# Transformer layers with block attention, gated linear attention, MLP, mLSTM and convolution

A Trainium2 kernel in Tile, and a series of changes to it. Each change is traced through the code, then its result is given.

The kernel streams packed weights from DRAM in chunks through three `raw` slots. `part` splits each piece outside `_NATIVE` into a rounded `hi` on ACT and a remainder `lo` on DVE, with four slots for each, and PE multiplies them with activations split the same way. `manual_schedule` keeps PE and ACT in code order, while other ready work may be reordered. Attention, convolution and parts of the norms and gates are written as generators in channels A, B and C, which `pump` steps along beside the main projections. The framework derives the semaphores from tile accesses, and a slot is reused only after every reader of the earlier tile has finished.

## The inputs

The reference program's inputs, by name, type and shape:

~~~text
x: float32 [1, 256, 1024]
norm1_g: float32 [1, 1024]
w_in: float32 [1, 1024, 6672]
moba_q_norm_g: float32 [1, 64]
moba_k_norm_g: float32 [1, 64]
t5_bias: float32 [32, 8]
gla_gate_up: float32 [1, 16, 512]
gla_gate_bias: float32 [1, 512]
gla_out_norm_g: float32 [1, 256]
w_branch_moba: float32 [1, 512, 1024]
w_branch_gla: float32 [1, 1024, 1024]
w_out: float32 [1, 1024, 1024]
norm2_g: float32 [1, 1024]
w_up: float32 [1, 1024, 4096]
w_down: float32 [1, 4096, 1024]
positions_2: int32 [1, 256]
even_g_pre_2: float32 [1, 1024]
even_g_post_2: float32 [1, 1024]
even_w_in_2: float32 [1, 1024, 7184]
even_b_gate_2: float32 [1, 16]
even_conv_w_2: float32 [1, 31, 1024]
even_conv_b_2: float32 [1, 1024]
even_gn_g_2: float32 [1, 1024]
even_gn_b_2: float32 [1, 1024]
even_hn_g_2: float32 [1, 1024]
even_w_out_2: float32 [1, 2048, 1024]
odd_g_pre_2: float32 [1, 1024]
odd_g_post_2: float32 [1, 1024]
odd_w_in_2: float32 [1, 1024, 2752]
odd_g_q_2: float32 [1, 384]
odd_w_uq_2: float32 [1, 384, 1536]
odd_g_kv_2: float32 [1, 256]
odd_w_ukv_2: float32 [1, 256, 2048]
odd_w_fd_2: float32 [1, 512, 512]
odd_w_out_2: float32 [1, 1536, 1024]
~~~

## The kernel

This version passes the check below. Parts that the changes do not touch are left out, as marked.

~~~python
import math
from contextlib import ExitStack
import numpy as np
import concourse.bass as bass
import concourse.tile as tile
from concourse import mybir
from concourse._compat import with_exitstack
F32 = mybir.dt.float32
F32R = mybir.dt.float32r
I32 = mybir.dt.int32
AF = mybir.ActivationFunctionType
ALU = mybir.AluOpType
AX = mybir.AxisListType
PSUM = bass.MemoryType.PSUM
DRAM = bass.MemoryType.DRAM
P = 128
S = 256
D = 1024
KD = D // P
CHUNK_COLS = 2048
SUB = 1024
LEAD = 2
TAPS = (1.5, 4)
_TR = str.maketrans({c: "_" for c in "(),' "})
EPS = 1e-6
LN_EPS = 1e-5
NEG = -1.0e30
def _weight_specs():
    specs = {}
    def add(key, src, cols, ktiles, cuts=None):
        cols = np.asarray(cols, dtype=np.int64)
        ktiles = list(ktiles)
        groups = [cols[i:i + 512] for i in range(0, len(cols), 512)]
        for gi, g in enumerate(groups):
            per = max(1, min(len(ktiles), CHUNK_COLS // len(g)))
            at = (cuts or list(range(0, len(ktiles), per))) + [len(ktiles)]
            for ci, (k0, k1) in enumerate(zip(at[:-1], at[1:])):
                specs[(key, gi, ci)] = (src, ktiles[k0:k1], g)
    r = np.arange
    add("moba_q", "w_in", r(0, 512), range(8), cuts=[0, 1, 2, 4])
    add("moba_k", "w_in", r(512, 1024), range(8))
    add("moba_v", "w_in", r(1024, 1536), range(8))
    add("gla_low", "w_in", r(3584, 3600), range(8))
    add("gla_q", "w_in", r(1536, 2048), range(8))
    add("gla_k", "w_in", r(2048, 2560), range(8))
    add("gla_v", "w_in", r(2560, 3584), range(8))
    add("gla_g", "w_in", r(3600, 4624), range(8))
    add("gate_m", "w_in", r(4624, 5648), range(8))
    add("gate_g", "w_in", r(5648, 6672), range(8))
    add("br_m", "w_branch_moba", r(1024), range(4))
    add("br_g", "w_branch_gla", r(1024), range(8))
# ... lines 52 to 71 left out
    add("e_za", even, r(2048, 3072), range(8))
    add("e_out", "even_w_out_2", r(1024), list(range(8, 16)) + list(range(8)))
    odd = "odd_w_in_2"
    kr = np.concatenate([640 + r(64), 640 + r(64)])
# ... lines 76 to 85 left out
    add("o_fd", "odd_w_fd_2", r(512), range(4))
    add("o_out", "odd_w_out_2", r(1024), [8, 9, 10, 11] + list(range(8)))
    off = {}
    n = 0
    for key, (src, kts, g) in specs.items():
        off[key] = (n, len(kts), len(g))
        n += P * len(kts) * len(g)
    return specs, off, n
_SPECS, _OFF, _NW = _weight_specs()
_MAIN = (
    [("moba_q", 0), ("moba_k", 0), ("moba_v", 0), ("gla_q", 0), ("gla_k", 0), ("gla_low", 0),
     ("gla_v", 0), ("gla_v", 1), ("gla_g", 0), ("gla_g", 1), ("gate_m", 0), ("gate_m", 1),
     ("br_m", 0), ("br_m", 1), ("gate_g", 0), ("gate_g", 1), ("br_g", 0), ("br_g", 1),
# ... lines 99 to 109 left out
_NATIVE = {("e_q", 0), ("e_k", 0), ("e_o", 0), ("e_o", 1), ("e_zb", 0)}
def _stream():
    chunks, subs, of = [], [], {}
    for key, gi in _MAIN:
        ci = 0
        k = 0
        of[(key, gi)] = []
        while (key, gi, ci) in _OFF:
            o, nk, n = _OFF[(key, gi, ci)]
            chunks.append((key, gi, ci, o, nk, n))
            per = max(1, SUB // n)
            for k0 in range(0, nk, per):
                m = min(per, nk - k0)
                of[(key, gi)].append(len(subs))
                subs.append((len(chunks) - 1, k0, m, n, k + k0, (key, gi) in _NATIVE))
            k += nk
            ci += 1
    assert len(chunks) == len(_OFF)
    return chunks, subs, of
_CHUNKS, _SUBS, _SUBOF = _stream()
_VECS = [
    ("norm1_g", 8), ("norm2_g", 8), ("moba_q_norm_g", 1), ("moba_k_norm_g", 1),
    ("gla_out_norm_g", 2), ("even_g_pre_2", 8), ("even_g_post_2", 8),
    ("even_conv_b_2", 8), ("even_gn_g_2", 8), ("even_gn_b_2", 8),
    ("even_hn_g_2", 8), ("odd_g_pre_2", 8), ("odd_g_post_2", 8), ("odd_g_q_2", 3),
    ("odd_g_kv_2", 2), ("bgate", 2), ("even_conv_w_2", 248),
]
_VOFF = {}
_NV = 0
for _n, _c in _VECS:
    _VOFF[_n] = (_NV, _c)
    _NV += _c
_NV0 = _VOFF["even_conv_w_2"][0]
def _t5_onehot():
    d = np.arange(S)
    large = 16 + (np.log(np.maximum(d, 1).astype(np.float32) / np.float32(16))
                  / np.float32(math.log(128 / 16)) * np.float32(16)).astype(np.int32)
    large = np.minimum(large, 31)
    bucket = np.where(d < 16, d, large)
    oh = np.zeros((P, 512), np.float32)
    for j in range(512):
        dist = 256 - j
        if 0 <= dist < S:
            oh[bucket[dist], j] = 1.0
        elif dist < 0:
            oh[32, j] = 1.0
    return oh
def _constants():
# ... lines 158 to 185 left out
    iv[:, 0] = np.tile(inv, 4)
    iv[:, 1] = np.tile(np.concatenate([-np.ones(32), np.ones(32)]), 2)
    c["inv"] = iv
    return c
_CONST = _constants()
_CNAMES = list(_CONST)
_COFF = {}
_NC = 0
# ... lines 194 to 196 left out
def _pack(inp):
    w = np.empty(_NW, np.float32)
    cache = {}
    for key, (src, kts, cols) in _SPECS.items():
        if src not in cache:
            cache[src] = np.asarray(inp[src])[0]
        a = cache[src]
        o, nk, n = _OFF[key]
        blk = np.zeros((P, nk, n), np.float32)
        ok = cols >= 0
        for j, kt in enumerate(kts):
            blk[:, j, ok] = a[kt * P:(kt + 1) * P][:, cols[ok]]
        w[o:o + P * nk * n] = blk.reshape(-1)
    v = np.zeros((P, _NV), np.float32)
    def put(name, arr):
        o, c = _VOFF[name]
        v[:, o:o + c] = arr
    for name, c in _VECS:
        if name in ("even_conv_w_2", "bgate", "moba_q_norm_g", "moba_k_norm_g"):
            continue
        put(name, np.asarray(inp[name]).reshape(c, P).T)
    for name in ("moba_q_norm_g", "moba_k_norm_g"):
        put(name, np.tile(np.asarray(inp[name]).reshape(64), 2)[:, None])
    cw = np.asarray(inp["even_conv_w_2"])[0]
    put("even_conv_w_2", cw.reshape(31, 8, P).transpose(2, 1, 0).reshape(P, 248))
    bg = np.asarray(inp["even_b_gate_2"])[0]
    bp = np.zeros((P, 2), np.float32)
# ... lines 224 to 226 left out
    bp[32:36, 1] = bg[12:16]
    put("bgate", bp)
    up = np.zeros((P, 512), np.float32)
    up[0:16] = np.asarray(inp["gla_gate_up"])[0]
# ... lines 231 to 234 left out
    x = np.asarray(inp["x"])[0]
    xt = np.ascontiguousarray(x.T.reshape(KD, P, S).transpose(1, 0, 2)).reshape(P, KD * S)
    pos = np.ascontiguousarray(np.asarray(inp["positions_2"]).astype(np.int32).reshape(1, S))
    return {
        "x": xt, "w": w, "vec": v, "up": up, "t5": t5, "pos": pos,
        "cst": np.concatenate([_CONST[n] for n in _CNAMES], 1),
    }
@with_exitstack
def tile_block(ctx: ExitStack, tc: tile.TileContext, x, w, vec, up, t5, pos, cst, out, dbg=None, upto=99):
    nc = tc.nc
    PE, DVE, POOL = nc.tensor, nc.vector, nc.gpsimd
    ctx.enter_context(tc.manual_schedule(engines={mybir.EngineType.PE, mybir.EngineType.Activation}))
    class Act:
        state = None
        copy = staticmethod(nc.scalar.copy)
        dma_start = staticmethod(nc.scalar.dma_start)
        def activation(self, o, i, fn, **kw):
            if fn in (AF.Exp, AF.Ln):
                if self.state != "ln_exp":
                    nc.scalar.preload_act_table_set("natural_log_exp_and_others")
                    self.state = "ln_exp"
            elif fn in (AF.Silu, AF.Sigmoid, AF.Sin):
                self.state = fn
            return nc.scalar.activation(o, i, fn, **kw)
    ACT = Act()
    cp = ctx.enter_context(tc.tile_pool(name="cp", bufs=1))
    wraw = ctx.enter_context(tc.tile_pool(name="wraw", bufs=3))
    whi = ctx.enter_context(tc.tile_pool(name="whi", bufs=4))
    wlo = ctx.enter_context(tc.tile_pool(name="wlo", bufs=4))
    xp = ctx.enter_context(tc.tile_pool(name="xp", bufs=1))
    rp = ctx.enter_context(tc.tile_pool(name="rp", bufs=2))
    pmm = ctx.enter_context(tc.tile_pool(name="pmm", bufs=4, space=PSUM))
    pat = ctx.enter_context(tc.tile_pool(name="pat", bufs=1, space=PSUM))
    dram = ctx.enter_context(tc.tile_pool(name="dram", bufs=1, space=DRAM))
    def dump(name, ap):
        if dbg and name in dbg:
            nc.sync.dma_start(dbg[name], ap)
    def f(ap):
        return ap.bitcast(F32)
    raws = {}
    parts = {}
    def load(c):
        if c in raws or c >= len(_CHUNKS):
            return
        key, gi, ci, o, nk, n = _CHUNKS[c]
        nm = "_".join(str(v) for v in (key, gi, ci)).translate(_TR)
        t = wraw.tile([P, nk, n], F32, tag="raw", name=f"wr_{nm}")
        nc.sync.dma_start(t, w[o:o + P * nk * n].rearrange("(p k n) -> p k n", k=nk, n=n))
        raws[c] = (t, nm)
    def part(i):
        if i in parts or i >= len(_SUBS):
            return
        c, k0, m, n, _, native = _SUBS[i]
        load(c)
        t, nm = raws[c]
        src = t[:, k0:k0 + m]
        if native:
            parts[i] = (src, None)
            return
        hi = whi.tile([P, m, n], F32R, tag="hi", name=f"wh_{nm}_{k0}")
        lo = wlo.tile([P, m, n], F32R, tag="lo", name=f"wl_{nm}_{k0}")
        ACT.copy(hi, src)
        DVE.tensor_sub(lo, src, f(hi))
        parts[i] = (hi, lo)
    def ahead(i):
        for k in range(i, min(i + LEAD + 1, len(_SUBS))):
            part(k)
        if i + LEAD + 2 < len(_SUBS):
            load(_SUBS[i + LEAD + 2][0])
    chans = {"A": [], "B": [], "C": []}
    rest = {"A": 0, "B": 0, "C": 0}
    def add(ch, gen, soon=False):
        chans[ch].insert(min(1, len(chans[ch])) if soon else len(chans[ch]), gen)
    def step(ch):
        if rest[ch] > 0:
            rest[ch] -= 1
            return
        q = chans[ch]
        while q:
            try:
                n = next(q[0])
                rest[ch] = (2 if n is None else n) - 1
                return
            except StopIteration:
                q.pop(0)
    taps = [0.0]
    def pump(t=1.5):
        step("A")
        step("B")
        taps[0] += t
        while taps[0] >= 1:
            taps[0] -= 1
            step("C")
    def drain(*names):
        for ch in names or chans:
            while chans[ch]:
                step(ch)
    def until(flags, key):
        while key not in flags:
            assert any(chans.values()), key
            pump()
    def side(ch, w_, name, shape=None):
        return pat.tile(shape or [P, 2, S], F32, tag=w_ + ch, name=name)
    main_at = [0]
    def begin(key, gi):
        assert _MAIN[main_at[0]] == (key, gi), (_MAIN[main_at[0]], key, gi)
        main_at[0] += 1
    def lin_f(key, gi, X, banks, first=True, m=P, Xf=None):
        begin(key, gi)
        sl = _SUBOF[(key, gi)]
# ... lines 345 to 382 left out
    def kl(h, l):
        return lambda k: (h[:, k], l[:, k])
    def mm2(name):
        return [pmm.tile([P, 2, S], F32, tag="mm", name=f"{name}{i}") for i in range(2)]
    def mm2t(name):
        return [pmm.tile([P, 512], F32, tag="mm", name=f"{name}{i}") for i in range(2)]
    def bc2(r, n=2):
        return r[:, None, :].to_broadcast([P, n, r.shape[-1]])
    def rsqrt(ps, n, eps_col, eps, shape, pool, tag, name, eng=None):
        eng = eng or DVE
        scale = 1.0 / n
        e = pool.tile(shape, F32, tag=tag + "e", name=f"{name}_e")
        ACT.activation(e, ps, AF.Ln, bias=eps_col, scale=scale)
        ACT.activation(e, e, AF.Exp, scale=-0.5)
        t = pool.tile(shape, F32, tag=tag + "t", name=f"{name}_t")
        eng.tensor_mul(t, e, e)
        DVE.scalar_tensor_tensor(t, ps, eps / scale, t, op0=ALU.add, op1=ALU.mult)
        DVE.tensor_scalar(t, t, -0.5 * scale, 1.5, op0=ALU.mult, op1=ALU.add)
        eng.tensor_mul(e, e, t)
        return e
    def split(hi, lo, src, eng=None):
        ACT.copy(hi, src)
        (eng or DVE).tensor_sub(lo, src, f(hi))
    cols = cp.tile([P, 4], F32, name="cols")
    POOL.memset(cols[:, 0:1], EPS)
    POOL.memset(cols[:, 1:2], 1.0)
    POOL.memset(cols[:, 2:3], LN_EPS)
    c_eps, c_one, c_lneps = cols[:, 0:1], cols[:, 1:2], cols[:, 2:3]
    ACT.activation(cols[:, 3:4], c_one, AF.Ln)
    xt = xp.tile([P, KD, S], F32, tag="h", name="xt")
    xv = x.rearrange("p (k s) -> p k s", s=S)
    vt = cp.tile([P, _NV], F32, name="vt")
    nc.scalar.dma_start(vt[:, 0:_NV0], vec[:, 0:_NV0])
    for c, (k0, k1) in enumerate(((0, 1), (1, 2), (2, 4))):
        nc.sync.dma_start(xt[:, k0:k1], xv[:, k0:k1])
        load(c)
    nc.sync.dma_start(xt[:, 4:6], xv[:, 4:6])
    nc.sync.dma_start(xt[:, 6:8], xv[:, 6:8])
    def vcol(name, j):
        o, _ = _VOFF[name]
        return vt[:, o + j:o + j + 1]
    def cload(pool, name, **kw):
        o, n = _COFF[name]
        t = pool.tile([P, n], F32, name=f"c_{name}", **kw)
        nc.sync.dma_start(t, cst[:, o:o + n])
        return t
    ones = cp.tile([P, P], F32, name="ones")
    POOL.memset(ones, 1.0)
    def new_x(name):
        Xh = xp.tile([P, KD, S], F32R, tag="Xh", name=f"{name}h")
        Xl = xp.tile([P, KD, S], F32R, tag="Xl", name=f"{name}l")
        return Xh, Xl
    def squares(sq, src, j):
        sl = slice(2 * j, 2 * j + 2)
        ACT.activation(sq[:, sl], src[:, sl], AF.Square)
        if j:
            DVE.tensor_add(sq[:, 0:2], sq[:, 0:2], sq[:, sl])
    def prep_k(X, src, gname, k):
        g = vcol(gname, k)
        ACT.activation(X[0][:, k], src[:, k], AF.Copy, scale=g)
        DVE.scalar_tensor_tensor(X[1][:, k], src[:, k], g, f(X[0][:, k]), op0=ALU.mult, op1=ALU.subtract)
    def prep(X, src, gname, sq, j):
        prep_k(X, src, gname, 2 * j)
        prep_k(X, src, gname, 2 * j + 1)
        if sq is not None:
            squares(sq, src, j)
    def spread(o, r):
        PE.matmul(o, lhsT=r.to_broadcast([P, P]) if r.shape[-1] == 1 else r, rhs=ident, start=True, stop=True)
    def sums(o, tiles, first=True, last=True):
        for i, t in enumerate(tiles):
            for th in range(2):
                PE.matmul(o[th], lhsT=t[:, th * P:th * P + P], rhs=ones[:, 0:2],
                          start=(first and i == 0), stop=(last and i == len(tiles) - 1))
    def gen_r(ch, tiles, n, name, res, col=False, wait=2, pool=rp, tag="R"):
        for _ in range(wait):
            yield
        ps = side(ch, "x", f"{name}_ss", [P, S])
        for i, t in enumerate(tiles):
            PE.matmul(ps, lhsT=ones, rhs=t, start=(i == 0), stop=(i == len(tiles) - 1))
        yield
        R = rsqrt(ps, n, c_eps, EPS, [P, S], pool, tag, name)
        res["R"] = R
        yield 2
        if col:
# ... lines 467 to 470 left out
            rc = rp.tile([P, 4], F32, tag="rc", name=f"{name}_rc")
            DVE.tensor_copy(rc, pc)
            res["rc"] = rc
    with ExitStack() as b1:
        p1 = b1.enter_context(tc.tile_pool(name="p1", bufs=1))
        tp = b1.enter_context(tc.tile_pool(name="tp1", bufs=2))
        def t2(name):
            return tp.tile([P, 2, S], F32, tag="t2", name=name, bufs=6)
        sq1 = p1.tile([P, KD, S], F32, tag="big", name="sq1")
        X1 = new_x("X1")
        for k in range(KD):
            prep_k(X1, xt, "norm1_g", k)
            if k < 4:
                part(k)
        for j in range(4):
            squares(sq1, xt, j)
        nc.scalar.dma_start(vt[:, _NV0:], vec[:, _NV0:])
        ident = cload(cp, "ident")
        bd64 = cload(p1, "bd64")
        upw = tp.tile([P, 512], F32, tag="t2", name="upw", bufs=6)
        nc.sync.dma_start(upw, up)
        r1 = {}
        add("A", gen_r("A", [sq1[:, 0], sq1[:, 1]], D, "X1", r1, col=True))
        BT = p1.tile([P, 8, 384], F32, tag="BT", name="BT")
        qz = p1.tile([P, 8, S], F32, tag="qz", name="qz")
        POOL.memset(qz, 0.0)
        kn = p1.tile([P, 4, S], F32, name="kn")
        def gen_t5(ch):
            oh = cload(tp, "onehot", tag="t2", bufs=6)
            t5t = p1.tile([P, 8], F32, name="t5t")
            nc.sync.dma_start(t5t, t5)
            yield
            yield
# ... lines 504 to 506 left out
            us = tp.tile([8, 512], F32, tag="t2", name="us", bufs=6)
            DVE.tensor_copy(us, pu)
            ud = dram.tile([8, 512], F32, name="ud")
# ... lines 510 to 517 left out
        gq8 = p1.tile([P, 1], F32, name="gq8")
        POOL.tensor_scalar(gq8, vcol("moba_q_norm_g", 0), 0.125, None, op0=ALU.mult)
        def gen_qk(ch, which, src):
            sq = []
# ... lines 522 to 531 left out
            for j in range(2):
                rq = rsqrt(ms[j], 1, c_eps, EPS, [P, 2, S], tp, "nq", f"rq{which}{j}")
                if which == "q":
                    for hh in range(2):
                        rows = slice(64 * hh, 64 * hh + 64)
                        dst = qz[rows, 4 * j:4 * j + 4].rearrange("p (a b) s -> p a b s", b=2)[:, :, hh, ::-1]
                        DVE.scalar_tensor_tensor(dst, src[j][rows], gq8[rows], rq[rows], op0=ALU.mult, op1=ALU.mult)
                else:
                    DVE.scalar_tensor_tensor(kn[:, 2 * j:2 * j + 2], src[j], vcol("moba_k_norm_g", 0), rq,
                                             op0=ALU.mult, op1=ALU.mult)
                yield
            yield
        XX = kl(*X1)
# ... lines 545 to 557 left out
        vm = p1.tile([P, 2, 512], F32, name="vm")
# ... lines 559 to 562 left out
        for th in range(2):
            ACT.activation(vm[:, th], b[th], AF.Copy, scale=rc1[:, 2 * th:2 * th + 1])
        ymh = p1.tile([P, 4, S], F32R, name="ymh")
        yml = p1.tile([P, 4, S], F32R, name="yml")
        done = {}
        def gen_moba(ch, j):
            po = None
            for hh in range(2):
                h = 2 * j + hh
# ... lines 572 to 575 left out
                st = tp.tile([P, 384], F32, tag="st", name=f"st{h}")
                DVE.tensor_add(st, sc, BT[:, h])
                nm = tp.tile([P, 4], F32, tag="nm", name=f"nm{h}")
# ... lines 579 to 581 left out
                pt = tp.tile([P, 384], F32, tag="pt", name=f"pt{h}")
                ACT.activation(pt[:, 0:128], st[:, 0:128], AF.Exp, bias=nm[:, 0:1], scale=1.0, accum_out=nm[:, 2:3])
                ACT.activation(pt[:, 128:384], st[:, 128:384], AF.Exp, bias=nm[:, 1:2], scale=1.0, accum_out=nm[:, 3:4])
                yield 1
                rs = tp.tile([P, 2], F32, tag="rs", name=f"rs{h}")
                DVE.reciprocal(rs, nm[:, 2:4])
                DVE.tensor_scalar(pt[:, 0:128], pt[:, 0:128], rs[:, 0:1], None, op0=ALU.mult)
                DVE.tensor_scalar(pt[:, 128:384], pt[:, 128:384], rs[:, 1:2], None, op0=ALU.mult)
                yield 1
                tr = side(ch, "x", f"tr{h}", [P, 384])
# ... lines 592 to 594 left out
                pT = tp.tile([P, 384], F32, tag="pT", name=f"pT{h}")
# ... lines 596 to 610 left out
        g3 = p1.tile([P, 3, 4, S], F32, tag="g3", name="g3")
        qd, kd, ki = g3[:, 0], g3[:, 1], g3[:, 2]
        for key, dst, sc_ in (("gla_q", qd, 128.0 ** -0.5), ("gla_k", kd, 1.0)):
            b = mm2(key)
            lin_f(key, 0, XX, b)
            for j in range(2):
                DVE.scalar_tensor_tensor(dst[:, 2 * j:2 * j + 2], b[j], sc_, bc2(R1), op0=ALU.mult, op1=ALU.mult)
        glow = p1.tile([P, S], F32, name="glow")
        POOL.memset(glow, 0.0)
        POOL.memset(glow[32:33], 1.0)
        b = [pmm.tile([P, 2, S], F32, tag="mm", name="glow_b")]
        lin_f("gla_low", 0, XX, b, m=16)
        DVE.tensor_mul(glow[0:16], b[0][0:16, 0, :], R1[0:16])
        rst = p1.tile([P, 2, S], F32, name="rst")
        POOL.memset(rst, 1.0)
        POOL.memset(rst.rearrange("p a (c t) -> p (a c) t", t=64)[:, :, 0:1], 0.0)
        eb = p1.tile([P, 4, S], F32, name="eb")
        kx = p1.tile([P, 4, P], F32, name="kx")
        qx = p1.tile([P, 4, P], F32, name="qx")
        def gen_gate(ch):
# ... lines 631 to 637 left out
            for j in range(2):
                z = zs[j]
                az = t2(f"az{j}")
                ACT.activation(az, z, AF.Abs)
                ACT.activation(az, az, AF.Exp, scale=-1.0)
                ACT.activation(az, az, AF.Ln, bias=c_one, scale=1.0)
                yield 1
                la = t2(f"la{j}")
                DVE.scalar_tensor_tensor(la, z, 0.0, az, op0=ALU.min, op1=ALU.subtract)
                sl = slice(2 * j, 2 * j + 2)
                bs = t2(f"bs{j}")
                DVE.tensor_tensor_scan(bs.rearrange("p a s -> p (a s)"), rst.rearrange("p a s -> p (a s)"),
                                       la.rearrange("p a s -> p (a s)"), 0.0, op0=ALU.mult, op1=ALU.add)
                yield 1
                ACT.activation(eb[:, sl], bs, AF.Exp, scale=1.0 / 16)
                POOL.tensor_mul(qd[:, sl], qd[:, sl], eb[:, sl])
                yield 1
                ei = t2(f"ei{j}")
                ACT.activation(ei, bs, AF.Exp, scale=-1.0 / 16)
                POOL.tensor_mul(ki[:, sl], kd[:, sl], ei)
                bv = bs.rearrange("p a (c t) -> p (a c) t", t=64)
                ed = t2(f"ed{j}")
                DVE.tensor_sub(ed.rearrange("p a (c t) -> p (a c) t", t=64),
                               bv[:, :, 63:64].to_broadcast([P, 8, 64]), bv)
                ACT.activation(ed, ed, AF.Exp, scale=1.0 / 16)
                POOL.tensor_mul(kd[:, sl], kd[:, sl], ed)
                yield
# ... lines 665 to 671 left out
        gv = p1.tile([P, 2, D], F32, name="gv")
        for gi in range(2):
            b = mm2t(f"gvb{gi}")
            lin_t("gla_v", gi, XX, b)
            for th in range(2):
                ACT.activation(gv[:, th, gi * 512:gi * 512 + 512], b[th], AF.Copy, scale=rc1[:, 2 * th:2 * th + 1])
        yg = p1.tile([P, KD, S], F32, tag="big", name="yg")
        def gen_gla(ch, h):
# ... lines 680 to 686 left out
            sT = tp.tile([P, 384], F32, tag="st", name=f"gsT{h}")
# ... lines 688 to 702 left out
            for dv in range(2):
                DVE.scalar_tensor_tensor(yg[:, 2 * h + dv], po[:, dv], vcol("gla_out_norm_g", dv), rg["R"], op0=ALU.mult, op1=ALU.mult)
            done[("g", h)] = 1
            yield 1
        for h in range(4):
            add("AB"[h % 2], gen_gla("AB"[h % 2], h))
        def gate(key, gname, func, tag):
            g = p1.tile([P, KD, S], F32, tag=tag, name=gname)
            for gi in range(2):
                b = mm2(f"{gname}{gi}")
                lin_f(key, gi, XX, b)
                for j in range(2):
                    DVE.tensor_mul(g[:, 4 * gi + 2 * j:4 * gi + 2 * j + 2], b[j], bc2(R1))
                ACT.activation(g[:, 4 * gi:4 * gi + 4], g[:, 4 * gi:4 * gi + 4], func)
            return g
# ... lines 718 to 737 left out
        Mh = p1.tile([P, KD, S], F32R, tag="BT", name="Mh")
        Ml = p1.tile([P, KD, S], F32R, tag="g3", name="Ml")
        for gi in range(2):
            b = mm2(f"brg{gi}")
            lin_f("br_g", gi, kl(ygh, ygl), b)
            for j in range(2):
# ... lines 744 to 746 left out
                split(Mh[:, sl], Ml[:, sl], gm[:, sl])
        h1 = xt
        sq2 = p1.tile([P, KD, S], F32, tag="big", name="sq2")
        X2 = new_x("X2")
        for gi in range(2):
            b = mm2(f"o1{gi}")
            lin_f("out1", gi, kl(Mh, Ml), b)
            for j in range(2):
                sl = slice(4 * gi + 2 * j, 4 * gi + 2 * j + 2)
                DVE.tensor_add(h1[:, sl], b[j], xt[:, sl])
                prep(X2, h1, "norm2_g", sq2, 2 * gi + j)
        r2 = {}
        add("A", gen_r("A", [sq2[:, 0], sq2[:, 1]], D, "X2", r2))
        dump("h1", h1)
        XX = kl(*X2)
# ... lines 762 to 768 left out
    xfp = bx.enter_context(tc.tile_pool(name="xfp", bufs=1))
    with ExitStack() as b2:
        p2 = b2.enter_context(tc.tile_pool(name="p2", bufs=1))
        tp = b2.enter_context(tc.tile_pool(name="tp2", bufs=3))
        acc = [pat.tile([P, 2, S], F32, tag=t, name=f"acc{t}") for t in ("xA", "yA", "xB", "yB")]
        hid = []
        def up_q(q):
            uh = tp.tile([P, KD, S], F32R, tag="uh", name=f"uh{q}", bufs=2)
            ul = tp.tile([P, KD, S], F32R, tag="ul", name=f"ul{q}", bufs=2)
            for gi in range(2):
# ... lines 779 to 783 left out
                for j in range(2):
                    sl = slice(4 * gi + 2 * j, 4 * gi + 2 * j + 2)
                    t = tp.tile([P, 2, S], F32, tag="ut", name=f"ut{q}{gi}{j}")
                    DVE.scalar_tensor_tensor(t, b[j], 0.0, bc2(R2), op0=ALU.max, op1=ALU.mult)
                    DVE.tensor_mul(t, t, t)
                    split(uh[:, sl], ul[:, sl], t)
            hid.append((uh, ul))
        def down_q(q, gi):
            lin_f(("down", q), gi, kl(*hid[q]), acc[2 * gi:2 * gi + 2], first=(q == 0))
# ... lines 793 to 803 left out
        pi = p2.tile([P, S], I32, name="pi")
        nc.gpsimd.dma_start(pi, pos.to_broadcast([P, S]))
        cosT = cp.tile([P, S], F32, name="cosT")
        sinT = cp.tile([P, S], F32, name="sinT")
        ang = tp.tile([P, S], F32, tag="rot", name="ang")
        kk = tp.tile([P, S], F32, tag="rot", name="kk")
        DVE.tensor_copy(ang, pi)
        DVE.tensor_scalar(ang, ang, iv[:, 0:1], None, op0=ALU.mult)
        magic = 1.5 * 2.0 ** 23
        DVE.tensor_scalar(kk, ang, 1.0 / (2 * math.pi), magic, op0=ALU.mult, op1=ALU.add)
        DVE.tensor_scalar(kk, kk, magic, None, op0=ALU.subtract)
        c1 = 6.28125
        c2 = 0.0019350051879882812
        c3 = 2 * math.pi - c1 - c2
        for c in (c1, c2, c3):
            DVE.scalar_tensor_tensor(ang, kk, -c, ang, op0=ALU.mult, op1=ALU.add)
        pif = 3.1415925
        DVE.tensor_scalar(ang, ang, pif, -pif, op0=ALU.min, op1=ALU.max)
        hp = p2.tile([P, 1], F32, name="hp")
        POOL.memset(hp, math.pi / 2)
        ACT.activation(sinT, ang, AF.Sin)
        ACT.activation(ang, ang, AF.Abs)
        ACT.activation(cosT, ang, AF.Sin, bias=hp, scale=-1.0)
        DVE.tensor_scalar(sinT, sinT, iv[:, 1:2], None, op0=ALU.mult)
        h2 = h1
        sq3 = p2.tile([P, KD, S], F32, name="sq3")
        xn = xfp.tile([P, KD, S], F32, name="xn")
        X3 = new_x("X3")
        for gi in range(2):
            down_q(3, gi)
            for j in range(2):
                jj = 2 * gi + j
                sl = slice(2 * jj, 2 * jj + 2)
                DVE.tensor_add(h2[:, sl], acc[jj], h1[:, sl])
                prep(X3, h2, "even_g_pre_2", sq3, jj)
        dump("h2", h2)
        r3 = {}
        def gen_xn(ch):
            yield from gen_r(ch, [sq3[:, 0], sq3[:, 1]], D, "X3", r3)
            for k in range(KD):
                DVE.scalar_tensor_tensor(xn[:, k], h2[:, k], vcol("even_g_pre_2", k), r3["R"], op0=ALU.mult, op1=ALU.mult)
                if k % 4 == 3:
                    yield
# ... lines 847 to 855 left out
        XX = kl(*X3)
        XF = lambda k: xn[:, k]
# ... lines 858 to 861 left out
    with ExitStack() as b3:
        p3 = b3.enter_context(tc.tile_pool(name="p3", bufs=1))
        tp = b3.enter_context(tc.tile_pool(name="tp3", bufs=2))
        def t2(name):
            return tp.tile([P, 2, S], F32, tag="t2", name=name, bufs=4)
        cent = cload(p3, "cent")
        sel = cload(p3, "sel").rearrange("p (j m) -> p j m", m=P)
        UP = S + 30
        u = p3.tile([P, KD, UP], F32, name="u")
        POOL.memset(u[:, :, 0:15], 0.0)
        POOL.memset(u[:, :, 15 + S:UP], 0.0)
        ca = p3.tile([P, KD, S], F32, name="ca")
# ... lines 874 to 901 left out
        def gen_conv(j):
            for tap in range(31):
                for i in (2 * j, 2 * j + 1):
                    wc = vcol("even_conv_w_2", i * 31 + tap)
                    src = u[:, i, tap:tap + S]
                    if tap == 0:
                        ACT.activation(ca[:, i], src, AF.Identity, bias=vcol("even_conv_b_2", i), scale=wc)
                    else:
                        DVE.scalar_tensor_tensor(ca[:, i], src, wc, ca[:, i], op0=ALU.mult, op1=ALU.add)
                    yield 1
            add("AB"[j % 2], gen_gln("AB"[j % 2], j), soon=True)
# ... lines 913 to 932 left out
        rows = p3.tile([P, 3, S], F32, name="rows")
        POOL.memset(rows, 0.0)
        G, Mr, EM = rows[:, 0], rows[:, 1], rows[:, 2]
        gc = p3.tile([P, 4, 64], F32, name="gc")
        ones256 = p3.tile([P, S], F32, name="ones256")
        POOL.memset(ones256, 1.0)
        b = [pmm.tile([P, 2, S], F32, tag="mm", name="egate")]
        lin_f("e_gate", 0, XX, b, Xf=XF)
        gp = b[0][:, 0]
        def gen_gates(ch):
            ig = tp.tile([64, S], F32, tag="row", name="ig", bufs=4)
            fz = tp.tile([64, S], F32, tag="row", name="fz", bufs=4)
            fl = tp.tile([64, S], F32, tag="row", name="fl", bufs=4)
            FC = tp.tile([64, S], F32, tag="row", name="FC", bufs=4)
# ... lines 947 to 973 left out
        qk = p3.tile([P, 2, 4, S], F32, name="qk")
# ... lines 975 to 979 left out
        v = p3.tile([P, 2, 4, 258], F32, name="v")
# ... lines 981 to 986 left out
        hm = p3.tile([P, 2, 4, S], F32, tag="hm", name="hm")
        hs = p3.tile([P, 8], F32, name="hs")
        mdone = {}
        def gen_mlstm(ch, h):
# ... lines 991 to 994 left out
            ss = tp.tile([P, 2, S], F32, tag="ss", name=f"ess{h}")
            ACT.copy(ss, sc)
            for d in range(2):
# ... lines 998 to 1003 left out
                sT = tp.tile([P, 384], F32, tag="sT", name=f"sT{h}{d}")
# ... lines 1005 to 1025 left out
                for th in range(2):
                    nb = nbs[th]
                    dd = tp.tile([P, 1], F32, tag="dd", name=f"dd{h}{d}{th}", bufs=4)
# ... lines 1029 to 1035 left out
            for th in range(2):
                junk = tp.tile([P, S], F32, tag="junk", name=f"junk{h}{th}", bufs=1)
# ... lines 1038 to 1047 left out
        def gate3(key, gname, func, tag, mid=None):
            g = p3.tile([P, KD, S], F32, tag=tag, name=gname)
            for gi in range(2):
                b = mm2(f"{gname}{gi}")
                lin_f(key, gi, XX, b, Xf=XF)
                for j in range(2):
                    ACT.activation(g[:, 4 * gi + 2 * j:4 * gi + 2 * j + 2], b[j], func)
                if mid:
                    mid(g, gi)
            return g
        so = gate3("e_o", "so", AF.Sigmoid, "so")
        def mid_z(g, gi):
            for j in (2 * gi, 2 * gi + 1):
                sl = slice(2 * j, 2 * j + 2)
                POOL.tensor_mul(so[:, sl], so[:, sl], g[:, sl])
        sz = gate3("e_zb", "sz", AF.Silu, "sz", mid_z)
        ybh = p3.tile([P, KD, S], F32R, name="ybh")
        ybl = p3.tile([P, KD, S], F32R, name="ybl")
# ... lines 1066 to 1084 left out
        def gen_ya(ch, j):
            while j not in gdone:
                yield 1
            sl = slice(2 * j, 2 * j + 2)
            for k in (2 * j, 2 * j + 1):
                ACT.activation(ca[:, k], ca[:, k], AF.Silu, bias=vcol("even_gn_b_2", k), scale=vcol("even_gn_g_2", k))
            DVE.tensor_mul(ca[:, sl], ca[:, sl], za[:, sl])
            yield 1
            split(yah[:, sl], yal[:, sl], ca[:, sl])
            ydone[8 + 2 * j] = ydone[9 + 2 * j] = 1
            yield 1
        for j in range(4):
            add("AB"[j % 2], gen_ya("AB"[j % 2], j))
        def Y3(k):
            until(ydone, k)
            return (ybh[:, k], ybl[:, k]) if k < 8 else (yah[:, k - 8], yal[:, k - 8])
        def post_tiles(gi, b, gname, yt, sq):
            for j in range(2):
                ACT.activation(sq[:, 4 * gi + 2 * j:4 * gi + 2 * j + 2], b[j], AF.Square)
            for j in range(2):
                for i in range(2):
                    k = 4 * gi + 2 * j + i
                    DVE.tensor_scalar(yt[:, k], b[j][:, i], vcol(gname, k), None, op0=ALU.mult)
            if gi == 0:
                POOL.tensor_add(sq[:, 0:2], sq[:, 0:2], sq[:, 2:4])
                POOL.tensor_add(sq[:, 0:1], sq[:, 0:1], sq[:, 1:2])
        def gen_post(sq, name, res):
            res["ps"] = [side("A", "x", f"{name}_s0", [P, 2]), side("A", "y", f"{name}_s1", [P, 2])]
            yield
            yield
            sums(res["ps"], [sq[:, 0]], last=False)
        def post_r(sq, name, res):
            ps = res["ps"]
            sums(ps, [sq[:, k] for k in range(4, 8)], first=False)
            rc = [rsqrt(ps[th][:, 0:1], D, c_eps, EPS, [P, 1], rp, f"rp{th}", f"{name}_r{th}") for th in range(2)]
            pb = side("B", "x", f"{name}_pb", [P, S])
            for th in range(2):
                spread(pb[:, th * P:th * P + P], rc[th])
            return pb
        sq3b = p3.tile([P, KD, S], F32, tag="so", name="sq3b")
        yt3 = p3.tile([P, KD, S], F32, tag="hm", name="yt3")
# ... lines 1126 to 1132 left out
        R = post_r(sq3b, "n3", pr)
# ... lines 1134 to 1145 left out
        XX = kl(*X4)
# ... lines 1147 to 1152 left out
    with ExitStack() as b4:
        p4 = b4.enter_context(tc.tile_pool(name="p4", bufs=1))
        tp = b4.enter_context(tc.tile_pool(name="tp4", bufs=2))
        def t2(name):
            return tp.tile([P, 2, S], F32, tag="t2", name=name, bufs=6)
# ... lines 1158 to 1160 left out
        cq = p4.tile([P, 5, S], F32, name="cq")
        kU = p4.tile([P, S], F32, name="kU")
        ch = p4.tile([P, 5, S], F32R, name="ch")
        cl = p4.tile([P, 5, S], F32R, name="cl")
        sqc = p4.tile([P, 5, S], F32, name="sqc")
        def lat(k0, k1):
            for k in range(k0, k1):
                g = vcol("odd_g_q_2", k) if k < 3 else vcol("odd_g_kv_2", k - 3)
                ACT.activation(ch[:, k], cq[:, k], AF.Copy, scale=g)
                DVE.scalar_tensor_tensor(cl[:, k], cq[:, k], g, f(ch[:, k]), op0=ALU.mult, op1=ALU.subtract)
            ACT.activation(sqc[:, k0:k1], cq[:, k0:k1], AF.Square)
# ... lines 1172 to 1174 left out
        b = [pmm.tile([P, 2, S], F32, tag="mm", name="oc1")]
# ... lines 1176 to 1180 left out
        krot = p4.tile([P, S], F32, name="krot")
        def gen_rq(ch_, nm, k0, k1, n):
            rk[nm] = {}
            yield from gen_r(ch_, [sqc[:, k] for k in range(k0, k1)], n, nm, rk[nm], col=(nm == "rkv"), wait=1, pool=p4, tag=nm)
            rk[nm + "R"] = rk[nm]["R"]
            yield
            if nm == "rq":
                pv = side(ch_, "y", "kV", [P, S])
                PE.matmul(pv, lhsT=perm, rhs=kU, start=True, stop=True)
                yield
                DVE.tensor_mul(krot, pv, sinT)
                DVE.tensor_mul(kU, kU, cosT)
                DVE.tensor_add(krot, krot, kU)
        add("A", gen_rq("A", "rq", 0, 3, 384))
        add("B", gen_rq("B", "rkv", 3, 5, 256))
        fi = p4.tile([P, 4, S], F32, name="fi")
# ... lines 1197 to 1200 left out
        frh = p4.tile([P, 4, S], F32R, name="frh")
        frl = p4.tile([P, 4, S], F32R, name="frl")
# ... lines 1203 to 1225 left out
        qn = p4.tile([P, KD, S], F32, tag="qn", name="qn")
        kn4 = p4.tile([P, KD, S], F32, tag="kn", name="kn4")
        qz4 = p4.tile([P, KD, S], F32, tag="qz", name="qz4")
        POOL.memset(qz4, 0.0)
        v4 = p4.tile([P, 2, D], F32, name="v4")
        CQ = lambda k: (ch[:, k], cl[:, k])
        CKV = lambda k: (ch[:, 3 + k], cl[:, 3 + k])
# ... lines 1233 to 1240 left out
        def gen_rope(ch_, j):
            pv = side(ch_, "x", f"qV{j}")
            PE.matmul(pv, lhsT=perm, rhs=qU[j], start=True, stop=True)
            yield
            qV = t2(f"qVs{j}")
            DVE.tensor_mul(qV, pv, bc2(sinT))
            POOL.tensor_mul(qU[j], qU[j], bc2(cosT))
            for hh in range(2):
                rw = slice(64 * hh, 64 * hh + 64)
                dst = qz4[rw, 4 * j:4 * j + 4].rearrange("p (a b) s -> p a b s", b=2)[:, :, hh]
                DVE.tensor_add(dst, qU[j][rw], qV[rw])
            yield
# ... lines 1253 to 1256 left out
        yc = p4.tile([P, KD, S], F32, tag="yc", name="yc")
        zc = p4.tile([P, KD, S], F32, tag="zc", name="zc")
        ych, ycl = None, None
        def gen_attn(ch_, h):
# ... lines 1261 to 1266 left out
            nm = tp.tile([P, 4], F32, tag="nm", name=f"onm{h}")
# ... lines 1268 to 1273 left out
            rs = tp.tile([P, 2], F32, tag="rs", name=f"ors{h}")
# ... lines 1275 to 1292 left out
        for gi, (key0, key1) in enumerate((("o_uq", "o_kn"), ("o_uq", "o_kn"))):
# ... lines 1294 to 1307 left out
            for h in range(4 * gi, 4 * gi + 4):
                add("AB"[h % 2], gen_attn("AB"[h % 2], h))
        def evac4(g, k0, b):
            for j in range(2):
                DVE.tensor_mul(g[:, k0 + 2 * j:k0 + 2 * j + 2], b[j], bc2(R4))
            ACT.activation(g[:, k0:k0 + 4], g[:, k0:k0 + 4], AF.Silu)
        zd = p4.tile([P, 4, S], F32, name="zd")
# ... lines 1315 to 1322 left out
        ydh = p4.tile([P, 4, S], F32R, name="ydh")
        ydl = p4.tile([P, 4, S], F32R, name="ydl")
# ... lines 1325 to 1335 left out
        def gen_y4(ch_, j):
            while ("h", 2 * j) not in odone or ("h", 2 * j + 1) not in odone:
                yield 1
            sl = slice(2 * j, 2 * j + 2)
            DVE.tensor_mul(yc[:, sl], yc[:, sl], zc[:, sl])
            yield 1
            split(ych[:, sl], ycl[:, sl], yc[:, sl])
            ysplit[j] = 1
            yield 1
        for j in range(4):
            add("A", gen_y4("A", j))
        def Y4(k):
            if k < 4:
                return ydh[:, k], ydl[:, k]
            until(ysplit, (k - 4) // 2)
            return ych[:, k - 4], ycl[:, k - 4]
        sq4b = p4.tile([P, KD, S], F32, tag="kn", name="sq4b")
        yt4 = p4.tile([P, KD, S], F32, tag="qn", name="yt4")
# ... lines 1354 to 1360 left out
        R = post_r(sq4b, "n4", pr)
# ... lines 1362 to 1366 left out
_INS = ["x", "w", "vec", "up", "t5", "pos", "cst"]
def kernel(**inputs):
# ... lines 1369 to 1374 left out
    for name in _INS:
        a = np.ascontiguousarray(packed[name])
        arrays[f"in_{name}_dram"] = a
        args.append(nc.dram_tensor(f"in_{name}_dram", a.shape, mybir.dt.from_np(a.dtype), kind="ExternalInput").ap())
    args.append(nc.dram_tensor("out_0_dram", (P, KD, S), F32, kind="ExternalOutput").ap())
# ... lines 1380 to 1385 left out
~~~

## The check

Each version is built for the chip and then run in the instruction-level simulator with its race detector on. The run must end, and the outputs must be finite and agree with the reference within bounds. A version can fail by a data race (a PSUM bank conflict among them), a semaphore race, a deadlock, NaN or inf, wrong values, a read of memory that it has not written, or a refusal by the build. The simulator fills memory that was never written with NaN and refuses most reads of bytes that still belong to an earlier tile. Tile gives a tile its slot at its first write; tiles of one tag take their slots in the order in which the code first writes them, while other ready work may be reordered; a deadlock over slots is found when the kernel is built.

## Change 1, to the kernel above

~~~diff
--- before.py
+++ after.py
@@ -412,12 +412,11 @@
     xt = xp.tile([P, KD, S], F32, tag="h", name="xt")
     xv = x.rearrange("p (k s) -> p k s", s=S)
     vt = cp.tile([P, _NV], F32, name="vt")
-    nc.scalar.dma_start(vt[:, 0:_NV0], vec[:, 0:_NV0])
-    for c, (k0, k1) in enumerate(((0, 1), (1, 2), (2, 4))):
-        nc.sync.dma_start(xt[:, k0:k1], xv[:, k0:k1])
-        load(c)
-    nc.sync.dma_start(xt[:, 4:6], xv[:, 4:6])
-    nc.sync.dma_start(xt[:, 6:8], xv[:, 6:8])
+    nc.scalar.dma_start(vt, vec)
+    nc.sync.dma_start(xt[:, 0:2], xv[:, 0:2])
+    load(0)
+    for j in range(1, 4):
+        nc.sync.dma_start(xt[:, 2 * j:2 * j + 2], xv[:, 2 * j:2 * j + 2])
     def vcol(name, j):
         o, _ = _VOFF[name]
         return vt[:, o + j:o + j + 1]
~~~

The change loads `vt` whole in one DMA, brings `xt` in by four two-slice pieces, and issues `load(0)` alone up front, while the later DMA into `vt[:, _NV0:]` stays. Two things are to be checked: whether that second write of `vt[:, _NV0:]` is ordered against every access to those columns, and whether each later chunk still reaches its `raw` slot before `part` reads it.

`nc.scalar.dma_start(vt, vec)` writes columns 0 to 338. The counts in `_VECS` before `even_conv_w_2` sum to `_NV0` = 91, so the DMA after `squares` rewrites 91 to 338 with the same values. The Trainium skill's page on DMA says that a shared queue does not order the writes of two DMAs; the tracked write-after-write makes the second wait for the first's completion. `vcol("norm1_g", k)` reads only columns 0 to 7 before it, and `gen_conv`, written after it, waits for it. The columns are ordered.

`load(0)` fills one of three `raw` slots. `part` calls `load(c)` before `t, nm = raws[c]`, so `part(1)` and `part(2)` bring chunks 1 and 2 into the other two. Chunk 3, loaded by `part(3)`, takes chunk 0's slot. Chunk 0 has one k tile, read only by `part(0)`'s `ACT.copy` and `DVE.tensor_sub`, which wait for no matmul, only for loads, the ACT work ahead of them and the first of four `hi` and `lo` slots. Each copy follows its own load, so this place holds too.

Verdict: it passes the check.

Result: the version passed the check.

## Change 2, on top of change 1

~~~diff
--- before.py
+++ after.py
@@ -27,17 +27,16 @@
 NEG = -1.0e30
 def _weight_specs():
     specs = {}
-    def add(key, src, cols, ktiles, cuts=None):
+    def add(key, src, cols, ktiles):
         cols = np.asarray(cols, dtype=np.int64)
         ktiles = list(ktiles)
         groups = [cols[i:i + 512] for i in range(0, len(cols), 512)]
         for gi, g in enumerate(groups):
             per = max(1, min(len(ktiles), CHUNK_COLS // len(g)))
-            at = (cuts or list(range(0, len(ktiles), per))) + [len(ktiles)]
-            for ci, (k0, k1) in enumerate(zip(at[:-1], at[1:])):
-                specs[(key, gi, ci)] = (src, ktiles[k0:k1], g)
+            for ci, k0 in enumerate(range(0, len(ktiles), per)):
+                specs[(key, gi, ci)] = (src, ktiles[k0:k0 + per], g)
     r = np.arange
-    add("moba_q", "w_in", r(0, 512), range(8), cuts=[0, 1, 2, 4])
+    add("moba_q", "w_in", r(0, 512), range(8))
     add("moba_k", "w_in", r(512, 1024), range(8))
     add("moba_v", "w_in", r(1024, 1536), range(8))
     add("gla_low", "w_in", r(3584, 3600), range(8))
@@ -139,7 +138,6 @@
 for _n, _c in _VECS:
     _VOFF[_n] = (_NV, _c)
     _NV += _c
-_NV0 = _VOFF["even_conv_w_2"][0]
 def _t5_onehot():
     d = np.arange(S)
     large = 16 + (np.log(np.maximum(d, 1).astype(np.float32) / np.float32(16))
@@ -436,13 +434,12 @@
         ACT.activation(sq[:, sl], src[:, sl], AF.Square)
         if j:
             DVE.tensor_add(sq[:, 0:2], sq[:, 0:2], sq[:, sl])
-    def prep_k(X, src, gname, k):
-        g = vcol(gname, k)
-        ACT.activation(X[0][:, k], src[:, k], AF.Copy, scale=g)
-        DVE.scalar_tensor_tensor(X[1][:, k], src[:, k], g, f(X[0][:, k]), op0=ALU.mult, op1=ALU.subtract)
     def prep(X, src, gname, sq, j):
-        prep_k(X, src, gname, 2 * j)
-        prep_k(X, src, gname, 2 * j + 1)
+        Xh, Xl = X
+        for k in (2 * j, 2 * j + 1):
+            g = vcol(gname, k)
+            ACT.activation(Xh[:, k], src[:, k], AF.Copy, scale=g)
+            DVE.scalar_tensor_tensor(Xl[:, k], src[:, k], g, f(Xh[:, k]), op0=ALU.mult, op1=ALU.subtract)
         if sq is not None:
             squares(sq, src, j)
     def spread(o, r):
@@ -477,13 +474,11 @@
             return tp.tile([P, 2, S], F32, tag="t2", name=name, bufs=6)
         sq1 = p1.tile([P, KD, S], F32, tag="big", name="sq1")
         X1 = new_x("X1")
-        for k in range(KD):
-            prep_k(X1, xt, "norm1_g", k)
-            if k < 4:
-                part(k)
+        for j in range(4):
+            prep(X1, xt, "norm1_g", None, j)
+            part(j)
         for j in range(4):
             squares(sq1, xt, j)
-        nc.scalar.dma_start(vt[:, _NV0:], vec[:, _NV0:])
         ident = cload(cp, "ident")
         bd64 = cload(p1, "bd64")
         upw = tp.tile([P, 512], F32, tag="t2", name="upw", bufs=6)
~~~

The change drops `cuts` so that `moba_q` uses even chunks, folds `prep_k` into `prep`, calls `part(j)` after each pair of slices, and removes `_NV0` and the later `vt` DMA. Two things are to be checked: whether the remaining DMA writes every `vt` column that `vcol` reads, and whether `_OFF`, `_SUBS` and `_pack` agree on the new `moba_q` layout.

The version it starts from already has `nc.scalar.dma_start(vt, vec)`, which fills all `_NV` = 339 columns. Counts before `even_conv_w_2` sum to 91, and `gen_conv`'s largest index, 7 * 31 + 30 = 247, is column 338. Every such `vcol` read lies inside that one write and waits for it; the removed DMA only repeated columns 91 to 338.

Without `cuts`, `moba_q` gets `per` = 2048 // 512 = 4, so two chunks of four k tiles. `_OFF` is built from `specs`. `_pack` stores each block as `(P, nk, n)` at `o`, and `load` reads `"(p k n)"` with the same three numbers. `_SUBS` halves each chunk, starting at k tiles 0, 2, 4 and 6. The size stays 128 * 8 * 512, so later offsets are unchanged. The layouts agree.

The four `part(j)` calls take those four subs: four of four `hi` and `lo` slots and two of three `raw` slots. No ACT copy ahead of `squares` waits for a matmul.

Verdict: it passes the check.

Result: the version passed the check.

## Change 3, to the kernel above

~~~diff
--- before.py
+++ after.py
@@ -478,13 +478,11 @@
             return tp.tile([P, 2, S], F32, tag="t2", name=name, bufs=6)
         sq1 = p1.tile([P, KD, S], F32, tag="big", name="sq1")
         X1 = new_x("X1")
-        for k in range(KD):
-            prep_k(X1, xt, "norm1_g", k)
-            if k < 4:
-                part(k)
+        for j in range(4):
+            prep(X1, xt, "norm1_g", None, j)
+            part(j)
         for j in range(4):
             squares(sq1, xt, j)
-        nc.scalar.dma_start(vt[:, _NV0:], vec[:, _NV0:])
         ident = cload(cp, "ident")
         bd64 = cload(p1, "bd64")
         upw = tp.tile([P, 512], F32, tag="t2", name="upw", bufs=6)
~~~

The change prepares `X1` in pairs of slices through `prep`, calls `part(j)` after each pair, and removes the DMA into `vt[:, _NV0:]`. Two things are to be checked: whether the four early `part` calls fit the `hi`, `lo` and `raw` slots in their new order, and whether every `vt` column read through `vcol` is written by a DMA that remains.

`cuts=[0, 1, 2, 4]` gives `moba_q` chunks of 1, 1, 2 and 4 k tiles, so subs 0 to 3 lie in chunks 0 to 3. `part(0)` to `part(3)` ask for four `hi` and four `lo` tiles from pools with `bufs=4`, so none waits for a matmul. Chunks 0 to 2 occupy the three `raw` slots; chunk 3 takes chunk 0's after `part(0)`'s `ACT.copy` and `DVE.tensor_sub` have read it. The early calls fit.

The counts in `_VECS` before `even_conv_w_2` sum to 91, which is `_NV0`. The DMA that stays, `nc.scalar.dma_start(vt[:, 0:_NV0], vec[:, 0:_NV0])`, writes columns 0 to 90 of 339. The deleted line was the writer of columns 91 to 338. `gen_conv` sets `wc = vcol("even_conv_w_2", i * 31 + tap)`, which is column 91 for `i` = 0 and `tap` = 0, and ACT reads it as `scale=wc`. That read meets bytes never written. A chip would convolve with whatever those bytes held, so the harm is not the simulator's alone.

Verdict: it reads memory that it has not written, or goes out of bounds.

Result: the version read memory that it had not written, or went out of bounds.

~~~text
RuntimeError: Attempt to read data for sbuf tensor vt_90 (id: 8) accessed memory that's uninitialized
~~~

## Change 4, on top of change 2

~~~diff
--- before.py
+++ after.py
@@ -27,7 +27,7 @@
 NEG = -1.0e30
 def _weight_specs():
     specs = {}
-    def add(key, src, cols, ktiles):
+    def add(key, src, cols, ktiles, cuts=None):
         cols = np.asarray(cols, dtype=np.int64)
         ktiles = list(ktiles)
         groups = [cols[i:i + 512] for i in range(0, len(cols), 512)]
@@ -130,14 +130,15 @@
     ("norm1_g", 8), ("norm2_g", 8), ("moba_q_norm_g", 1), ("moba_k_norm_g", 1),
     ("gla_out_norm_g", 2), ("even_g_pre_2", 8), ("even_g_post_2", 8),
     ("even_conv_b_2", 8), ("even_gn_g_2", 8), ("even_gn_b_2", 8),
-    ("even_hn_g_2", 8), ("odd_g_pre_2", 8), ("odd_g_post_2", 8), ("odd_g_q_2", 3),
-    ("odd_g_kv_2", 2), ("bgate", 2), ("even_conv_w_2", 248),
+    ("even_hn_g_2", 8), ("even_conv_w_2", 248), ("odd_g_pre_2", 8),
+    ("odd_g_post_2", 8), ("odd_g_q_2", 3), ("odd_g_kv_2", 2), ("bgate", 2),
 ]
 _VOFF = {}
 _NV = 0
 for _n, _c in _VECS:
     _VOFF[_n] = (_NV, _c)
     _NV += _c
+_NV0 = _VOFF["even_conv_w_2"][0]
 def _t5_onehot():
     d = np.arange(S)
     large = 16 + (np.log(np.maximum(d, 1).astype(np.float32) / np.float32(16))
@@ -410,11 +411,12 @@
     xt = xp.tile([P, KD, S], F32, tag="h", name="xt")
     xv = x.rearrange("p (k s) -> p k s", s=S)
     vt = cp.tile([P, _NV], F32, name="vt")
-    nc.scalar.dma_start(vt, vec)
-    nc.sync.dma_start(xt[:, 0:2], xv[:, 0:2])
-    load(0)
-    for j in range(1, 4):
-        nc.sync.dma_start(xt[:, 2 * j:2 * j + 2], xv[:, 2 * j:2 * j + 2])
+    nc.scalar.dma_start(vt[:, 0:_NV0], vec[:, 0:_NV0])
+    for c, (k0, k1) in enumerate(((0, 1), (1, 2), (2, 4))):
+        nc.sync.dma_start(xt[:, k0:k1], xv[:, k0:k1])
+        load(c)
+    nc.sync.dma_start(xt[:, 4:6], xv[:, 4:6])
+    nc.sync.dma_start(xt[:, 6:8], xv[:, 6:8])
     def vcol(name, j):
         o, _ = _VOFF[name]
         return vt[:, o + j:o + j + 1]
~~~

The change moves `even_conv_w_2` ahead of the `odd_*` and `bgate` entries in `_VECS`, restores `_NV0` and an unused `cuts` parameter, loads `vt[:, 0:_NV0]`, and interleaves `xt` pieces with three `load` calls. Two things are to be checked: whether every `vt` column that `vcol` reads is written, and whether chunks 0 to 2 fit the three `raw` slots until `part` consumes them.

The eleven `_VECS` entries from `norm1_g` to `even_hn_g_2` sum to 68 columns, and `even_conv_w_2` now follows them, so `_NV0` = 68. The convolution weights take columns 68 to 315, and the `odd_*` and `bgate` entries take 316 to 338. The version it starts from filled all 339 columns through `nc.scalar.dma_start(vt, vec)`; the line put in its place stops at `vt[:, 0:_NV0]`, columns 0 to 67. In the third block `gen_conv` reads `vcol("even_conv_w_2", i * 31 + tap)`, column 68 at its first tap, as `scale=wc`. `lat` in the fourth block reads `odd_g_q_2` from column 332, later in the code. These reads find no written bytes; a chip would use whatever lay there.

`moba_q` here has two chunks of four k tiles, so `load(0)` to `load(2)` bring those two and the first `moba_k` chunk into three `raw` slots. `part(0)` to `part(3)` read the first two and load nothing more. The slots suffice, so the unwritten columns of `vt` decide.

Verdict: it reads memory that it has not written, or goes out of bounds.

Result: the version read memory that it had not written, or went out of bounds.

~~~text
RuntimeError: Attempt to read data for sbuf tensor vt_90 (id: 8) accessed memory that's uninitialized
~~~
